# A change to a kernel

A Trainium2 kernel in raw Bass. Each change is traced through the code before it is run; then its result is given, and at the end why.

## The inputs

From the reference program:

~~~python
D_MODEL = 1024
BATCH = 1
SEQ = 1024
DEPTH = 1
CHUNK = 64
CONV_CH = D_MODEL // 2
CONV_WIDTH = 31
RET_HEADS = 8
RET_DV = (D_MODEL // 2) // RET_HEADS
RET_DK = RET_DV // 2
D_MIX = CONV_CH + RET_HEADS * RET_DV
N_MEM = 256
XATTN_HEADS = 4
XATTN_HEAD_DIM = D_MODEL // XATTN_HEADS
D_FF = 4 * D_MODEL
ROPE_BASE = 10000.0
EPS = 1e-6
IN_SPLITS = (CONV_CH, CONV_CH, RET_HEADS * RET_DK, RET_HEADS * RET_DK, RET_HEADS * RET_DV, RET_HEADS * RET_DV)
D_IN = sum(IN_SPLITS)
GRID_W = 64
CTX_LEN = 256
N_HEADS = 8
N_KV_HEADS = 2
HEAD_DIM = 64
GQA_GROUP = N_HEADS // N_KV_HEADS
ATT_WIDTH = N_HEADS * HEAD_DIM
KV_WIDTH = N_KV_HEADS * HEAD_DIM
CONV_WIDTH_2 = D_MODEL - ATT_WIDTH
CONV_GROUPS = 8
CONV_K = 3
WINDOW = 128
BLOCK = 128
ROPE_THETA = 10000.0
N_EXPERTS = 16
EC_CAPACITY_FACTOR = 2
D_EXPERT = 1024
IN_WIDTH = ATT_WIDTH + 2 * KV_WIDTH + 3 * CONV_WIDTH_2
_drawn_inputs = setup_inputs
def setup_inputs(seed=0):
    out = dict(first_inputs(seed))
    for name, value in second_inputs(seed + 1).items():
        if name != "x":
            out[name + "_2"] = value
    return out
def setup_inputs(seed=0):
    import zlib
    import numpy as np
    out = dict(_drawn_inputs(seed))
    spreads = {}
    factors = {'norm_mix_w': 2.868,
     'conv_b': 3.204,
     'conv_ln_w': 5.297,
     'conv_ln_b': 6.616,
     'ret_gn_w': 6.232,
     'norm_xattn_w': 8.0,
     'norm_mem_w': 8.0,
     'norm_mlp_w': 3.073,
     'ctx_2': 3.867,
     'b_ada_2': 4.615,
     'sink_2': 8.0,
     'g_ffn_2': 3.066}
    for name, (base, spread) in spreads.items():
        noise = np.random.default_rng([zlib.crc32(name.encode()), seed]).standard_normal(out[name].shape)
        drawn = base * np.exp(spread * noise) if base else spread * noise
        out[name] = __import__('jax').numpy.asarray(drawn.astype(out[name].dtype))
    for name, factor in factors.items():
        out[name] = (out[name] * factor).astype(out[name].dtype)
    return out
~~~

## The kernel

This version passes the check below. Parts that the changes do not touch are left out, as marked.

~~~python
from contextlib import ExitStack
import numpy as np
import concourse.bass as bass
from concourse import mybir
from concourse.alu_op_type import AluOpType as ALU
ACT = mybir.ActivationFunctionType
F32 = mybir.dt.float32
F32R = mybir.dt.float32r
BF16 = mybir.dt.bfloat16
I32 = mybir.dt.int32
U32 = mybir.dt.uint32
AX = mybir.AxisListType.X
P = 128
S = 1024
D = 1024
NT = S // P
KT = D // P
CC = 512
TAPS = 31
HALF_TAPS = 10
CONV_OPS = 4 * TAPS + 2 * HALF_TAPS
# ... lines 22 to 30 left out
NE, CAP = 16, 128
# ... lines 32 to 34 left out
CI = 0
CO = CI + P
CF = CO + P
CM = CF + 16
CC2 = CM + 2 * P
CSEL = CC2 + 2 * NT * 32
CPERS = CSEL + 8
# ... lines 42 to 56 left out
    tok = np.arange(S)
# ... lines 58 to 77 left out
def build(nc, x, mem, positions, norm_mix_w, w_in, conv_w, conv_b, conv_ln_w, conv_ln_b, ret_gn_w, w_out,
# ... lines 79 to 86 left out
    K = 1024
    O_RAW, O_WH, O_WL = BASE, BASE + 16 * K, BASE + 32 * K
    O_AH, O_AL = BASE + 48 * K, BASE + 80 * K
    O_R = BASE + 112 * K
    O_S = O_R + 80 * K + 512
    O_T = O_S + 7 * K + 256
    def at(name, shape, dt, off):
        return nc.alloc_sbuf_tensor_at(name, shape, dt, offset=off)
# ... lines 95 to 97 left out
    AH = at("act_hi", [P, 8, S], F32R, O_AH)
    AL = at("act_lo", [P, 8, S], F32R, O_AL)
    X = at("x_tokens", [P, NT, D], F32, O_R + 48 * K + 512)
# ... lines 101 to 104 left out
    CST = at("consts_sb", [P, CPERS], F32, o); o += CPERS * 4
    SS = at("sum_squares", [P, 64], F32, o); o += 256
    SD = at("root_mean_square", [P, 64], F32, o); o += 256
    RS = at("rms_scale", [P, 64], F32, o); o += 256
# ... lines 109 to 115 stand in the diff
    assert o <= O_T, (o, O_T)
    IDN = CST[:, CI:CI + P]
    ONESM = CST[:, CO:CO + P]
    COS2 = CST[:, CC2:CC2 + NT * 32].rearrange("p (t f) -> p t f", t=NT)
    SIN2 = CST[:, CC2 + NT * 32:CC2 + 2 * NT * 32].rearrange("p (t f) -> p t f", t=NT)
    U = at("conv_in", [P, 4, S + PADT], F32, O_R)
    YC = at("conv_out", [P, 4, S], F32, O_R + 16 * K + 512)
# ... lines 123 to 125 left out
    SQ = at("conv_squares", [P, 4, S], F32, O_R)
    CH = at("conv_hi", [P, 4, S], F32R, O_R + 16 * K + 512)
# ... lines 128 to 177 left out
    GF = at("gain_row_final", [P, D], F32, O_T + 4 * K)
# ... lines 179 to 195 left out
    assert o <= O_S
    P2 = at("w_probs", [P, 2, 640], F32, O_T)
    OTN = at("w_out_T", [P, 512], F32, O_T + 5 * K)
    PT4 = at("w_probs_T", [P, 2, 5, 4, P], F32, O_R + 8 * K)
    GT1 = at("gate_row1", [P, D], F32, O_R)
# ... lines 201 to 216 stand in the diff
    EW = [at(f"expert_w{i}", [P, 4, D], F32, O_WH + 16 * K * i) for i in range(6)]
    XS = at("expert_rows", [P, D], F32, O_R + 24 * K)
    XTH = at("expert_rows_T_hi", [P, 8, P], F32R, O_R + 28 * K)
    XTL = at("expert_rows_T_lo", [P, 8, P], F32R, O_T)
    EWH = [at(f"expert_w_hi{i}", [P, 4, D], F32R, a) for i, a in enumerate((O_RAW, O_R + 32 * K + 512, O_R + 64 * K + 512, O_R + 4 * K))]
    EWL = [at(f"expert_w_lo{i}", [P, 4, D], F32R, O_WH + 16 * K * i) for i in range(4)]
# ... lines 223 to 231 left out
    BK = [PAIR[i // 2][:, 512 * (i % 2):512 * (i % 2 + 1)] for i in range(8)]
    with ExitStack() as stack:
        def sem(name):
            return stack.enter_context(nc.semaphore(name))
        w_raw = [sem("w_raw0"), sem("w_raw1")]
        w_hi, w_ready, w_used = sem("w_hi_made"), sem("w_ready"), sem("w_used")
# ... lines 238 to 240 left out
        cst_in, x_in, vec_in, gain_in = sem("cst_in"), [sem(f"x_and_expert_w_in{t}") for t in range(NT)], sem("vec_in"), sem("gain_in")
        dve_link, act_link, pool_link = sem("dve_link"), sem("act_link"), sem("pool_link")
        links = {"dve": 0, "act": 0, "pool": 0}
        def dlink(ins):
            links["dve"] += 1
            ins.then_inc(dve_link, 1)
            nc.vector.wait_ge(dve_link, links["dve"])
# ... lines 248 to 305 left out
        def sp_load(b, half, src, width=512, when=None):
# ... lines 307 to 336 left out
        def tok(t):
            return slice(t * P, (t + 1) * P)
        def gemm_tokens(b, n0, lo=0, hi=NT, before=None, after=None, lhs=None, rhs_cols=(0, 512), lhs_k=None):
# ... lines 340 to 358 left out
        def gemm_features(b, n0, before=None, after=None, off=0):
# ... lines 360 to 401 left out
        def norm_hi(i, dst):
            for hb in range(2):
                q = 2 * i + hb
                nc.scalar.wait_ge(nm_tp, q + 1)
                nc.scalar.activation(dst[:, 4 * hb:4 * hb + 4, :], BK[4 + q % 4][:, :].rearrange("p (c n) -> p c n", c=4),
                                     ACT.Copy).then_inc(nm_hi, 1)
        def norm_lo(i, hi, dst):
            for hb in range(2):
                q = 2 * i + hb
                nc.vector.wait_ge(nm_hi, q + 1)
                nc.vector.tensor_tensor(dst[:, 4 * hb:4 * hb + 4, :],
                                        BK[4 + q % 4][:, :].rearrange("p (c n) -> p c n", c=4),
                                        hi[:, 4 * hb:4 * hb + 4, :], ALU.subtract).then_inc(nm_lo, 1)
# ... lines 415 to 447 left out
        def residual_dve(b, n0, ni, gain_count, loaded=None):
            for half in range(2):
                if half == 1:
                    nc.vector.wait_ge(gain_in, gain_count)
                for t in range(NT):
# ... lines 453 to 459 left out
                    nc.vector.tensor_tensor(xs, xs, acc(n), ALU.add).then_inc(acc_dve, 1)
# ... lines 461 to 470 left out
        ADA_COLS = 6 * D // 512
        ADA_BOTH = 2
# ... lines 473 to 483 stand in the diff
            sem(s) for s in ("ret_y_gated", "ret_sq", "ret_var", "ret_sd", "ret_yn", "ret_ty", "ret_hi", "ret_lo"))
        ret_gg, ret_in = sem("ret_gate_gained"), sem("ret_consts_in")
        ln_mean, ln_d, ln_sq, ln_var, ln_sd, ln_rstd, ln_yn, ln_silu, ln_hi, ln_lo = (
            sem("ln_" + s) for s in ("mean", "d", "sq", "var", "sd", "rstd", "yn", "silu", "hi", "lo"))
        x2_in = [sem(f"x_again{t}") for t in range(NT)]
        rows_in = sem("mem_and_ctx_rows_in")
        xa_s, xa_m, xa_e, xa_p, xa_t, xa_pt, xa_o, xa_hi, xa_lo = (
            sem("xa_" + s) for s in ("scores", "max", "exp", "probs", "probs_T", "copied", "out", "hi", "lo"))
        u_sq, u_hi, u_lo = sem("hidden_squared"), sem("hidden_hi_made"), sem("hidden_lo_made")
        mod_in, gain_made = sem("mod_rows_in"), sem("gain_made")
# ... lines 494 to 509 stand in the diff
        W_SPLIT = 4 * (B_W2 + 2)
        ex_xt, ex_xc, ex_g, ex_sg, ex_u, ex_he, ex_ht, ex_hc, ex_d, ex_y, ex_gv = (
            sem("ex_" + s) for s in ("rows_T", "rows_copied", "gate", "silu", "up", "hidden", "hidden_T", "hidden_copied",
# ... lines 513 to 518 left out
        def _(sp):
            sp.dma_start(GAIN[:, :], norm_mix_w.partition_broadcast(P)).then_inc(cst_in, 16)
            for t in range(NT):
                sp.dma_start(X[:, t, :], x[0, tok(t), :]).then_inc(x_in[t], 16)
                if t == 0:
                    sp.dma_start(CST[:, :], consts).then_inc(cst_in, 16)
# ... lines 525 to 543 left out
            with sp.Fori(0, NFB - 1) as f:
                for half in range(2):
                    sp.wait_ge(w_ready, f * 8 + 4 * B_ML + 2 * (half + 1))
                    sp.dma_start(two_rows(half), down_piece(f, half)).then_inc(w_raw[half], 16)
                for half in range(2):
                    sp.wait_ge(w_ready, f * 8 + 4 * (B_ML + 1) + 2 * (half + 1))
                    sp.dma_start(raw[:, half, :, :], up_piece(f + 1, half)).then_inc(w_raw[half], 16)
            for half in range(2):
                sp.wait_ge(w_ready, 4 * (B_I2 - 2) + 2 * (half + 1))
# ... lines 553 to 560 left out
            def load_expert(e, m, half, when=None):
                slot = 2 * m + half
                if when is not None:
                    sp.wait_ge(frees[slot], when)
# ... lines 565 to 569 left out
                sp.dma_start(EW[slot][:, :, :], src.rearrange("(k p) n -> p k n", p=P)).then_inc(ew_in[slot], 16)
# ... lines 571 to 593 left out
        def _(pool):
            def row(dst, src, s):
                nc.gpsimd.dma_start(dst, src.partition_broadcast(dst.shape[0])).then_inc(s, 16)
# ... lines 597 to 657 left out
            def mod_store(f, i):
                pool.wait_ge(mod_made, 2 * (f - 1) + (i + 1))
                pool.sem_inc(pool_link, 1)
                pool.dma_start(mod_d[:, bass.ds(1024 * (f - 1) + 512 * i, 512)], MODB[:, i, :],
                               accum_op=ALU.add).then_inc(mod_out[i], 16)
# ... lines 663 to 687 left out
            row(GC[:, :], g_mix_2[0], rows_in)
            row(SHC[:, :], mod_d[1, 0:D], rows_in)
# ... lines 690 to 692 left out
            row(RT2[:, :, :].rearrange("p a n -> p (a n)"), mod_d[1, D:2 * D], rows_in)
            pool.wait_ge(x_saved, 16 * NT)
            pool.wait_ge(nm_xn, N_CTX)
            pool.memset(KZ4[64:128, 0:4:2, :], 0.0).then_inc(kz_zero, 1)
            pool.memset(KZ4[0:64, 1:4:2, :], 0.0).then_inc(kz_zero, 1)
            pool.wait_ge(acc_ready, T_KV + 10)
            pool.memset(U2[:, :, 0:S + 2:S + 1], 0.0).then_inc(u2_pad, 1)
# ... lines 700 to 706 stand in the diff
                pool.dma_start(X[:, t, :], xsave_d[tok(t), :]).then_inc(x2_in[t], 16)
            pool.dma_start(WR[:, :, :], w_router_2[0].rearrange("(k p) n -> p k n", p=P)).then_inc(wr_in, 16)
            for t in range(NT):
                pool.wait_ge(x3_new, t + 1)
                pool.dma_start(acc_d[tok(t), :], X[:, t, :]).then_inc(x3_out, 16)
# ... lines 712 to 728 stand in the diff
                    continue
                if e == NE - 1:
                    pool.indirect_dma_start(XZ[:, :], None, acc_d[:, :], bass.IndirectOffsetOnAxis(ap=GI[:, e:e + 1], axis=0)).then_inc(xs_in, 16)
                    continue
                pool.wait_ge(ex_y, e + 2)
                pool.indirect_dma_start(acc_d[:, :], bass.IndirectOffsetOnAxis(ap=GI[:, e:e + 1], axis=0), YE[:, :], None,
                                        compute_op=ALU.add).then_inc(y_out, 16)
                pool.wait_ge(y_out, 16 * e + 16)
                pool.sem_inc(y_free, 1)
            pool.wait_ge(fin_out, 16 * NT)
            pool.wait_ge(pl_x, 8 + NT + 1)
            pool.indirect_dma_start(out[0], bass.IndirectOffsetOnAxis(ap=GI[:, NE - 1:NE], axis=0), XZ[:, :], None).then_inc(y_out, 16)
            pool.wait_ge(y_out, 16 * NE)
        @block.scalar
        def _(act):
# ... lines 744 to 753 left out
            act.wait_ge(c_tp, 1)
            act.activation(CS[:, :, :], BK[2][:, 0:16].rearrange("p (a k) -> p a k", a=2), ACT.Silu).then_inc(c_silu, 1)
# ... lines 756 to 765 left out
            act.wait_ge(trig, 1)
            act.activation(CS1[:, :, :, :], ANK[:, :, :, :], ACT.Sin).then_inc(trig, 1)
# ... lines 768 to 939 left out
            def rot_copy(r):
                act.wait_ge(rt_tp, r + 1)
                ps = BK[4 + r % 4]
                if r < 8:
                    act.activation(QT2[:, :, tok(r)], ps.rearrange("p (c n) -> p c n", c=4), ACT.Copy).then_inc(rt_cp, 1)
                    return
                act.wait_ge(kz_zero, 2)
# ... lines 947 to 950 left out
                act.activation(KZ4[64:128, 1, i_], ps[64:128, P:2 * P], ACT.Copy).then_inc(rt_cp, 1)
# ... lines 952 to 959 left out
            for m in range(8):
                if m == 0:
                    act.wait_ge(u2_pad, 1)
# ... lines 963 to 966 left out
                act.activation(U2[:, c, 1 + h * 512:1 + (h + 1) * 512], acc(T_CG + m), ACT.Copy).then_inc(acc_act, 1)
# ... lines 968 to 970 left out
            for c in range(4):
                act.activation(AH[:, 4 + c, :], C2[:, c, :], ACT.Copy).then_inc(c2_hi, 1)
            act.wait_ge(c2_lo, 4)
            for v in range(64 + 15):
# ... lines 975 to 988 left out
                if v >= 11 and (v - 11) % 8 == 0 and v < 64 + 11:
# ... lines 990 to 993 left out
                    act.activation(RLT[:, :], BK[6 + (t + 1) % 2][:, :], ACT.Copy).then_inc(at_rb, 1)
                if v >= 15 and (v - 15) % 8 == 0 and v < 64 + 15:
                    t = (v - 15) // 8
                    act.wait_ge(at_on, t + 1)
                    act.activation(AH[:, 0:4, tok(t)], OTN[:, :].rearrange("p (c n) -> p c n", c=4), ACT.Copy).then_inc(at_hi, 1)
            split_hi(B_W2 + 1)
            def router_exp(t):
# ... lines 1001 to 1009 stand in the diff
                    act.wait_ge(nm_tp, q + 1)
                    if t >= 2 and hb == 0:
                        act.wait_ge(rt_r, t - 1)
                    act.activation(HTR[:, t % 2, 4 * hb:4 * hb + 4, :], BK[4 + q % 2].rearrange("p (c n) -> p c n", c=4),
                                   ACT.Copy).then_inc(nm_hi, 1)
            for t in range(NT + 4):
                if 1 <= t <= NT:
                    h2_copy(t - 1)
                if t < NT:
                    act.wait_ge(x3_new, t + 1)
                    if t >= 2:
                        act.wait_ge(h2_out[t % 2], 16 * (t // 2))
                    elif t == 0:
                        act.wait_ge(gain_made, 3)
# ... lines 1024 to 1031 stand in the diff
                    act.activation(EWH[slot][:, 2 * j:2 * j + 2, :], EW[slot][:, 2 * j:2 * j + 2, :], ACT.Copy).then_inc(w_hi, 1)
            def expert_rows_hi(e):
                act.wait_ge(ex_xt, e + 1)
                act.activation(XTH[:, :, :], PAIR[3][:, :].rearrange("p (c n) -> p c n", c=8), ACT.Copy).then_inc(ex_xc, 1)
            expert_w_hi(0, 0)
            for n in range(2):
                act.wait_ge(h2_out[n], 16 * (NT // 2))
# ... lines 1039 to 1045 stand in the diff
                act.wait_ge(ex_g, e + 1)
                if not first:
                    act.wait_ge(ex_he, e)
                act.activation(SG[:, :], PAIR[0][:, :], ACT.Silu).then_inc(ex_sg, 1)
# ... lines 1050 to 1056 left out
                act.activation(HTE[:, :, :], PAIR[3][:, :].rearrange("p (c n) -> p c n", c=8), ACT.Copy).then_inc(ex_hc, 1)
# ... lines 1058 to 1064 left out
            act.wait_ge(ex_y, NE + 2)
            plain_stats(8 + NT, XZ[:, :], JB)
        @block.vector
        def _(dve):
            dve.wait_ge(cst_in, 32)
            for t in range(NT):
# ... lines 1071 to 1075 left out
                if t == 5:
                    dve.wait_ge(vec_in, 16 * 9)
                    dve.wait_ge(c_tp, 2)
                    dve.tensor_copy(VT[:, :, :], BK[3][:, 64:212].rearrange("p (c r) -> p c r", c=4)).then_inc(vt_sb, 1)
# ... lines 1080 to 1082 left out
            dve.tensor_copy(MKB[:, :, :], CST[:, CM:CM + 2 * P].rearrange("p (a n) -> p a n", a=2)).then_inc(vt_sb, 1)
            def angles():
# ... lines 1085 to 1106 left out
                dve.tensor_copy(POSF[:, 0:1], POS[:, 0:1]).then_inc(trig, 1)
# ... lines 1108 to 1118 left out
            def conv_tap(c, halves):
                j = taps_done[c][halves[0]]
                lo, n = 512 * halves[0], 512 * len(halves)
# ... lines 1122 to 1293 left out
            def ada_piece(f, i, both, first=False):
# ... lines 1295 to 1300 left out
                for k in (kk, kk + 1):
                    for v in vs:
# ... lines 1303 to 1305 left out
                        else:
                            dve.wait_ge(ada_n, done + (len(vs) * (k - 1) + v + 1))
                            ins = dve.scalar_tensor_tensor(out=sums, in0=w, scalar=CS[:, v, k:k + 1], in1=sums,
# ... lines 1309 to 1411 left out
            for j in range(3):
                for c in range(4):
                    if j == 0:
                        i_ = dve.tensor_scalar(C2[:, c, :], U2[:, c, 0:S], VT[:, c, 34:35], None, ALU.mult)
                    else:
                        dve.wait_ge(c2_n, 4 * (j - 1) + c + 1)
                        i_ = dve.scalar_tensor_tensor(out=C2[:, c, :], in0=U2[:, c, j:j + S], scalar=VT[:, c, 34 + j:35 + j],
                                                      in1=C2[:, c, :], op0=ALU.mult, op1=ALU.add)
                    i_.then_inc(c2_n, 1)
            dve.wait_ge(c2_n, 12)
# ... lines 1422 to 1428 left out
            for c in range(4):
                dve.wait_ge(c2_hi, c + 1)
                dve.tensor_tensor(AL[:, 4 + c, :], C2[:, c, :], AH[:, 4 + c, :], ALU.subtract).then_inc(c2_lo, 1)
            for v in range(64 + 16):
                if 2 <= v <= 65 and v % 2 == 1:
                    probs_copy(v - 2, dve.tensor_copy, dve, at_c)
                if v < 64:
# ... lines 1436 to 1441 left out
                    if h == 7:
                        dve.wait_ge(at_m, v + 1)
                        dve.tensor_tensor(ES2[:, 8 * t:8 * t + 8], NM2[:, 8 * t:8 * t + 8], SINK[:, :], ALU.add).then_inc(at_sx, 1)
                if v >= 9 and (v - 9) % 8 == 0 and v < 64 + 9:
# ... lines 1446 to 1449 left out
                    dlink(dve.reciprocal(ls, ls))
                    if t >= 1:
                        dve.wait_ge(at_rt, t)
                    dve.tensor_copy(RLX[:, :, :, :], ls.rearrange("p (c a) -> p c a", a=2).unsqueeze(3).to_broadcast([P, 4, 2, AD])
# ... lines 1454 to 1458 left out
                    dve.tensor_tensor(OTN[:, :], BK[6 + t % 2][:, :], RLT[:, :], ALU.mult).then_inc(at_on, 1)
                if v >= 16 and (v - 16) % 8 == 0 and v < 64 + 16:
                    t = (v - 16) // 8
# ... lines 1462 to 1467 stand in the diff
            dve.wait_ge(gain_made, 3)
            def router_max(t):
                dve.wait_ge(rt_r, t + 1)
                dlink(dve.tensor_reduce(RST[:, 2, t:t + 1], BK[6 + t % 2][:, 0:NE], AX, ALU.max))
                dve.tensor_scalar(RST[:, 0, t:t + 1], RST[:, 2, t:t + 1], -1.0, None, ALU.mult).then_inc(rt_m, 1)
# ... lines 1473 to 1482 stand in the diff
                            split_lo(B_W2 + 1)
                        n = T_W2 + 8 * half + t
# ... lines 1485 to 1490 left out
                        i_ = dve.tensor_tensor(xs, xs, tmp, ALU.add)
                        if half == 1:
                            i_.then_inc(x3_new, 1)
                        else:
                            dlink(i_)
                    if half == 1:
                        if t < NT:
                            norm_rows(N_EXP + t, X[:, t, :], shift=SHIFT)
# ... lines 1499 to 1519 stand in the diff
                if not first:
                    dve.wait_ge(ex_ht, e)
                dve.tensor_tensor(HE[:, :], SG[:, :], PAIR[1][:, :], ALU.mult).then_inc(ex_he, 1)
            def expert_y(e1):
                dve.wait_ge(ex_y, e1)
                dve.tensor_copy(GVC[:, :], GV[:, bass.ds(e1 - 1, 1)] if not isinstance(e1, int) else GV[:, e1 - 1:e1]).then_inc(ex_gv, 1)
# ... lines 1526 to 1528 left out
                dve.scalar_tensor_tensor(out=YE[:, :], in0=PAIR[2][:, :], scalar=GVC[:, 0:1], in1=GT2[:, :], op0=ALU.mult,
                                         op1=ALU.mult).then_inc(ex_y, 1)
            def expert_w_lo(slot, e):
                for j in range(2):
                    c = slice(2 * j, 2 * j + 2)
                    dve.wait_ge(w_hi, 8 * e + (W_SPLIT + 2 * slot + j + 1))
                    dve.tensor_tensor(EWL[slot][:, c, :], EW[slot][:, c, :], EWH[slot][:, c, :], ALU.subtract).then_inc(w_ready, 1)
            def expert_rows_lo(e):
                dve.wait_ge(ex_xc, e + 1)
                dve.tensor_tensor(XTL[:, :, :], PAIR[3][:, :].rearrange("p (c n) -> p c n", c=8), XTH[:, :, :],
                                  ALU.subtract).then_inc(ex_xl, 1)
            def expert_dve(e, first=False, more=True):
                if more:
                    expert_w_lo(0, e + 1)
                expert_hidden(e, first)
                if more:
                    expert_w_lo(1, e + 1)
                    expert_rows_lo(e + 1)
                    expert_w_lo(2, e + 1)
# ... lines 1548 to 1557 stand in the diff
            expert_y(NE - 1)
            expert_hidden(NE - 1)
            dve.wait_ge(ex_y, NE)
            dve.tensor_copy(GVC[:, :], GV[:, NE - 1:NE]).then_inc(ex_gv, 1)
            dve.wait_ge(ex_gv, NE)
            dve.wait_ge(gain_in, 64)
# ... lines 1564 to 1566 left out
            for half in range(2):
                cols = slice(512 * half, 512 * (half + 1))
# ... lines 1569 to 1571 left out
                dve.tensor_tensor(XZ[:, cols], XZ[:, cols], YE[:, cols], ALU.add).then_inc(ex_y, 1)
            plain_rows(8 + NT, XZ[:, :])
        @block.tensor
        def _(pe):
# ... lines 1576 to 1579 left out
            pe.transpose(BK[2][:, 0:16], C8[:, :], CST[0:16, CI:CI + 16]).then_inc(c_tp, 1)
            for c in range(4):
                m = pe.transpose(BK[3][:, 64 + 37 * c:64 + 37 * (c + 1)], VEC[:, c * P:(c + 1) * P], CST[0:37, CI:CI + 37])
            m.then_inc(c_tp, 1)
            for i, (c, part, h) in enumerate(CONV_ORDER):
# ... lines 1585 to 1587 left out
                if i == 2:
                    pe.wait_ge(c_silu, 1)
                if i == 3:
                    pe.wait_ge(vt_sb, 1)
# ... lines 1592 to 1595 left out
                for k in range(8):
                    if i % 8 == 0 and k % 2 == 0:
                        pe.wait_ge(w_ready, 4 * b + k // 2 + 1)
# ... lines 1599 to 1631 left out
            def ret_sum(t):
                if t >= 1:
# ... lines 1634 to 1637 left out
                    for g in range(2):
                        pe.matmul(BK[7][:, 256 * g:256 * (g + 1)], QX[:, t % 2, g, :], STATE[:, g, :], start=(g == 0), stop=False,
                                  skip_group_check=True)
# ... lines 1641 to 1683 left out
            def mixed_lhs(t):
                def hi(k):
                    return (CH if k < 4 else AH)[:, k, tok(t)]
                def lo(k):
# ... lines 1688 to 1839 left out
            pe.wait_ge(rt_cp, 18)
            pe.wait_ge(acc_dve, freed(T_BG + 7)[1])
            for v in range(64 + 11):
# ... lines 1843 to 1875 left out
                if 6 <= v <= 69:
# ... lines 1877 to 1887 left out
                    for n in range(part + more * (part > 0), part + more + 1):
                        for par in range(2):
                            m = pe.matmul(BK[6 + t % 2][64 * par:64 * par + 64, 256 * kv:256 * kv + 256],
                                          V2[:, keys[n], 64 * kv:64 * kv + 64], PT4[:, g % 2, n, par:4:2, :], start=(n == 0),
                                          stop=(n == len(keys) - 1), skip_group_check=True)
                    if part == 3:
                        m.then_inc(at_o, 1)
            pe.wait_ge(at_lo, 8)
            pe.wait_ge(c2_lo, 4)
            gemm_tokens(B_W2, T_W2)
# ... lines 1898 to 1925 stand in the diff
                    m = pe.transpose(PAIR[3][:, k * P:(k + 1) * P], XS[:, k * P:(k + 1) * P], IDN)
                m.then_inc(ex_xt, 1)
            def product(pair, lhs, slot, e, full, half_done):
                for k in range(8):
                    if k % 4 == 0:
                        pe.wait_ge(ew_in[slot + k // 4], 16 * e + 32)
                    for half in range(2):
                        m = pe.matmul(PAIR[pair][:, 512 * half:512 * (half + 1)], lhs[:, k, :],
                                      EW[slot + k // 4][:, k % 4, 512 * half:512 * (half + 1)], start=(k == 0), stop=(k == 7))
# ... lines 1935 to 1937 left out
            def split_product(pair, slot, e, full, half_done):
                for k in range(8):
                    w = slot + k // 4
                    if k % 2 == 0:
                        pe.wait_ge(w_ready, 8 * e + (W_SPLIT + 2 * slot + k // 2 + 1))
                    for half in range(2):
                        c = slice(512 * half, 512 * (half + 1))
                        m = mm3(PAIR[pair][:, c], XTH[:, k, :], XTL[:, k, :], EWH[w][:, k % 4, c], EWL[w][:, k % 4, c], k == 0, k == 7)
# ... lines 1946 to 1958 stand in the diff
                pe.wait_ge(ex_y, e1)
                product(2, HTE, 4, e1 - 1, ex_d, ew_half[2])
            def hidden_T(e, copies):
                pe.wait_ge(ex_he, e + 1)
                pe.wait_ge(ex_xl, copies)
                for k in range(8):
                    m = pe.transpose(PAIR[3][:, k * P:(k + 1) * P], HE[:, k * P:(k + 1) * P], IDN)
# ... lines 1966 to 1972 stand in the diff
            with pe.Fori(1, NE - 1) as e:
                gate_up(e)
                pe.wait_ge(ex_hc, e)
# ... lines 1976 to 1978 left out
            pe.wait_ge(ex_xl, NE)
            pe.wait_ge(ex_sg, NE - 1)
            split_product(0, 0, NE - 1, ex_g, ew_half[0])
            down(NE - 1)
            pe.wait_ge(ex_he, NE - 1)
            split_product(1, 2, NE - 1, ex_u, ew_half[1])
            hidden_T(NE - 1, NE)
            pe.wait_ge(ex_hc, NE)
            pe.wait_ge(ex_y, NE)
# ... lines 1988 to 2010 left out
~~~

## The check

Each version is built for the chip and then run in the instruction-level simulator with its race detector on. The run must end, and the outputs must be finite and agree with the reference within bounds. A version can fail by a data race, a semaphore race, a deadlock, NaN or inf, wrong values, a read of memory that it has not written, or a refusal by the build. The simulator fills memory that was never written with NaN and refuses most reads of bytes that still belong to an earlier tile.

## Change 1, to the kernel above

~~~diff
--- before.py
+++ after.py
@@ -109,7 +109,9 @@
     VT = at("vectors_T", [P, 4, 37], F32, o); o += 608
     CS = at("silu_c", [P, 2, 8], F32, o); o += 64
     IDB = at("identity_bf16", [P, P], BF16, o); o += 256
-    MKB = at("masks_bf16", [P, 2, P], BF16, o); o += 512
+    MKB = at("masks_bf16", [P, 2, P], BF16, o)
+    TRI = at("ones_to_column", [P, P], BF16, o)
+    ONEB = at("ones_bf16", [P, P], BF16, o + 256); o += 512
     SINK = at("sink_row", [P, 8], F32, o); o += 32
     NSINK = at("minus_sink", [P, 8], F32, o); o += 32
     EPSC = at("eps_col", [P, 1], F32, o); o += 32
@@ -201,16 +203,28 @@
     SCT = at("scale_row", [P, D], F32, O_R + 4 * K)
     T1 = at("gated", [P, 2, 512], F32, O_T)
     HTR = at("router_in_T", [P, 2, 8, P], F32, O_R + 8 * K)
-    WR = at("router_w", [P, 8, NE], F32, O_R + 16 * K + 512)
-    o = O_R + 17 * K
+    o = O_R + 20 * K
+    WR = at("router_w", [P, 8, NE], F32, o); o += 512
     RST = at("router_stats", [P, 4, 8], F32, o); o += 128
     REX = at("router_exp", [P, 2, NE], F32, o); o += 128
-    AFF = at("affinity", [P, 2, NE], F32, o); o += 128
-    AFT = at("affinity_T", [NE, S], F32, o); o += 4096
-    TV = at("top_values", [NE, CAP], F32, o); o += 512
-    TI = at("top_index", [NE, CAP], U32, o); o += 512
-    TIF = at("top_index_f32", [NE, CAP], F32, o); o += 512
-    assert o <= O_R + 24 * K
+    SOT = at("slot_of_token", [P, NT, NE], F32, o); o += 512
+    RSEL = at("token_and_gate", [P, NT, NE, 5], BF16, o); o += 1280
+    IOTA = at("slot_numbers", [P, CAP], F32, o); o += 512
+    GGS = at("chosen", [P, NE, 5], F32, o); o += 320
+    TIDF = at("chosen_token", [P, NE], F32, o); o += 64
+    GVT = at("chosen_gate", [P, NE], F32, o); o += 64
+    assert o <= O_R + 23 * K + 512
+    o = O_R + 28 * K
+    AFFALL = at("affinity", [P, NT, 32], F32, o); o += 1024
+    LST = at("affinity_lists", [P, 2 * P], F32, o)
+    SOP = at("slot_parts", [P, 2, NT, NE], F32, o); o += 1024
+    SRT = at("sorted_lists", [P, CAP], F32, o); o += 512
+    MRG = at("other_list", [P, CAP], F32, o); o += 512
+    GRST = at("gate_rest", [P, NT, NE], F32, O_R + 62 * K + 512)
+    MSK = at("chosen_masks", [P, 2, NT, NE], BF16, o)
+    BIT = at("merged_lists", [P, 2, CAP], F32, o); o += 1024
+    assert o <= O_R + 32 * K
+    OHB = at("one_hot", [P, 6, NT, CAP], BF16, O_R + 52 * K + 512)
     GV = at("gates", [P, NE], F32, O_R + 23 * K + 512)
     GI = at("token_of_slot", [P, NE], U32, O_R + 23 * K + 576)
     GVC = at("gate_now", [P, 1], F32, O_R + 23 * K + 640)
@@ -473,11 +487,11 @@
         ada_in = [sem("ada_in0"), sem("ada_in1")]
         bias_in, mod_made, mod_out = sem("bias_in"), sem("mod_made"), [sem("mod_out0"), sem("mod_out1")]
         ada_n, ada_free, ada_acc = sem("ada_products"), sem("ada_piece_used"), sem("ada_acc")
-        c_tp, c_silu = sem("c_transposed"), sem("c_silu")
-        vt_sb = sem("vectors_ready")
+        c_tp, c_silu = sem("c_transposed"), sem("c_silu_then_masks")
+        vt_sb = sem("vectors_then_ones_ready")
         pad_done = sem("pad_done")
-        trig = sem("trig_ready")
-        conv_n = sem("conv_ops")
+        trig = sem("trig_then_token_gates_ready")
+        conv_n = sem("conv_ops_then_one_hot")
         ret_tp, ret_qx, ret_k, ret_kz = sem("ret_qk_T"), sem("ret_q_decayed"), sem("ret_k_copied"), sem("ret_kz")
         ret_s, ret_st, ret_y, ret_kv, ret_state = (sem(s) for s in ("ret_s", "ret_masked", "ret_y_sum", "ret_kv_sum", "ret_state_new"))
         ret_yg, ret_sq, ret_var, ret_sd, ret_yn, ret_ty, ret_hi, ret_lo = (
@@ -494,16 +508,17 @@
         wr_in, gt2_in = sem("router_w_in"), sem("gate_row2_in")
         pl_sq, pl_sd, pl_x = sem("final_sum"), sem("final_rms"), sem("final_rows")
         x_saved = sem("x_saved")
-        rt_tp, rt_cp, kz_zero = sem("rot_transposed"), sem("rot_copied"), sem("k_zeroed")
-        u2_pad, c2_n, c2_hi, c2_lo = sem("short_conv_pad"), sem("short_conv_ops"), sem("short_conv_hi"), sem("short_conv_lo")
+        rt_tp, rt_cp, kz_zero = sem("rot_transposed"), sem("rot_copied"), sem("k_zeroed_then_slots")
+        u2_pad, c2_n, c2_hi, c2_lo = sem("short_conv_pad_then_token_tiles"), sem("short_conv_ops_then_chosen"), sem("short_conv_hi"), sem("short_conv_lo")
         at_s, at_m, at_e, at_t, at_c, at_ca, at_o = (
             sem("wa_" + s) for s in ("scores", "max", "exp", "probs_T", "copied_dve", "copied_act", "out_T"))
         at_sx, at_es, at_rl, at_rt, at_rb, at_on, at_hi, at_lo = (
             sem("wa_" + s) for s in ("sink_sum", "sink_exp", "inverse", "inverse_T", "inverse_copied", "normed", "hi", "lo"))
         h2_out, x3_out = [sem("h2_out0"), sem("h2_out1")], sem("x3_out")
-        x3_new, rt_r, rt_m, rt_e, rt_a, rt_at, rt_ac = (
-            sem("router_" + s) for s in ("x", "sum", "max", "exp", "aff", "aff_T", "aff_copied"))
-        tk, tk_tp, tk_out = sem("topk"), sem("topk_T"), sem("topk_out")
+        x3_new, rt_r, rt_m, rt_e, rt_a, rt_at = (
+            sem("router_" + s) for s in ("x", "sum", "max", "exp", "aff", "aff_T"))
+        tk, tk_tp, tk_out = sem("smallest_chosen"), sem("smallest_chosen_T"), sem("chosen_out")
+        sel_c, sel_r, sel_m, sel_p, oh_made, oh_done = vt_sb, trig, c_silu, kz_zero, conv_n, c2_n
         ew_in, ew_half = x_in[:6], [sem(f"expert_w_half{i}") for i in range(3)]
         xs_in, y_out, y_free = sem("expert_rows_in"), sem("expert_out_stored"), sem("expert_out_free")
         ex_xl = sem("ex_rows_lo")
@@ -700,7 +715,10 @@
             pool.wait_ge(c2_lo, 4)
             row(GT1[:, :], mod_d[0, 2 * D:3 * D], mod_in)
             row(SCT[:, :], mod_d[0, 4 * D:5 * D], mod_in)
+            pool.memset(AFFALL[:, :, :], -1.0).then_inc(u2_pad, 1)
             pool.wait_ge(at_lo, 8)
+            for t in range(NT):
+                pool.memset(RSEL[:, t, :, 0], float(P * t)).then_inc(u2_pad, 1)
             row(GAIN[:, :], g_ffn_2[0], mod_in)
             row(SHIFT[:, :], mod_d[0, 3 * D:4 * D], mod_in)
             for t in range(NT):
@@ -712,17 +730,36 @@
                 pool.wait_ge(nm_xn, N_EXP + t + 1)
                 pool.dma_start(h2_d[tok(t), :], XN[:, t % 2, :]).then_inc(h2_out[t % 2], 16)
             row(GT2[:, :], mod_d[0, 5 * D:6 * D], gt2_in)
+            def first_w_lo(slot):
+                for j in range(2):
+                    c = slice(2 * j, 2 * j + 2)
+                    pool.wait_ge(w_hi, W_SPLIT + 2 * slot + j + 1)
+                    pool.tensor_tensor(EWL[slot][:, c, :], EW[slot][:, c, :], EWH[slot][:, c, :], ALU.subtract).then_inc(w_ready, 1)
             pool.wait_ge(x3_out, 16 * NT)
+            pool.wait_ge(rt_a, NT)
+            aff = AFFALL[:, :, 0:NE]
+            pool.tensor_copy(RSEL[:, :, :, 2], aff).then_inc(sel_r, 1)
+            pool.wait_ge(sel_r, 3)
+            pool.tensor_tensor(GRST[:, :, :], aff, RSEL[:, :, :, 2], ALU.subtract).then_inc(sel_r, 1)
+            pool.wait_ge(sel_r, 4)
+            pool.tensor_copy(RSEL[:, :, :, 3], GRST[:, :, :]).then_inc(sel_r, 1)
+            pool.wait_ge(sel_r, 5)
+            pool.tensor_tensor(RSEL[:, :, :, 4], GRST[:, :, :], RSEL[:, :, :, 3], ALU.subtract).then_inc(sel_r, 1)
+            first_w_lo(0)
+            first_w_lo(1)
             for n in range(2):
                 pool.wait_ge(h2_out[n], 16 * (NT // 2))
-            pool.wait_ge(tk_out, 1)
-            row(GF[:, :], g_final_2, gain_in)
             pool.sem_inc(y_free, 1)
             def gather(e):
                 pool.indirect_dma_start(XS[:, :], None, h2_d[:, :], bass.IndirectOffsetOnAxis(ap=GI[:, e:e + 1], axis=0)).then_inc(xs_in, 16)
+            pool.wait_ge(tk_out, 1)
             gather(0)
+            row(GF[:, :], g_final_2, gain_in)
+            first_w_lo(2)
+            first_w_lo(3)
             for e in range(-2, NE):
                 if e < NE - 3:
+                    pool.wait_ge(tk_out, 2 if e < 1 else 3)
                     pool.wait_ge(ex_xt, e + 3)
                     gather(e + 3)
                 if e < 0:
@@ -1001,9 +1038,6 @@
                 act.wait_ge(rt_m, t + 1)
                 act.activation(REX[:, t % 2, :], BK[6 + t % 2][:, 0:NE], ACT.Exp, bias=RST[:, 0, t:t + 1],
                                accum_out=RST[:, 1, t:t + 1]).then_inc(rt_e, 1)
-            def router_copy(t):
-                act.wait_ge(rt_at, t + 1)
-                act.activation(AFT[:, tok(t)], BK[6 + t % 2][0:NE, P:2 * P], ACT.Copy).then_inc(rt_ac, 1)
             def h2_copy(t):
                 for hb in range(2):
                     q = 2 * (N_EXP + t) + hb
@@ -1024,8 +1058,6 @@
                     norm_stats(N_EXP + t, X[:, t, :])
                 if 2 <= t < NT + 2:
                     router_exp(t - 2)
-                if 3 <= t < NT + 3:
-                    router_copy(t - 3)
             def expert_w_hi(slot, e):
                 act.wait_ge(ew_in[slot], 16 * e + 32)
                 for j in range(2):
@@ -1039,7 +1071,6 @@
             expert_w_hi(1, 0)
             act.wait_ge(x3_out, 16 * NT)
             expert_w_hi(2, 0)
-            act.wait_ge(tk_out, 1)
             expert_w_hi(3, 0)
             expert_rows_hi(0)
             def expert_act(e, more=True, first=False):
@@ -1462,6 +1493,8 @@
                     dve.wait_ge(at_hi, t + 1)
                     dve.tensor_tensor(AL[:, 0:4, tok(t)], OTN[:, :].rearrange("p (c n) -> p c n", c=4), AH[:, 0:4, tok(t)],
                                       ALU.subtract).then_inc(at_lo, 1)
+            dve.memset(ONEB[:, :], 1.0)
+            dve.tensor_scalar(TRI[:, :], CST[:, CM + P:CM + 2 * P], 0.0, None, ALU.is_lt).then_inc(sel_c, 1)
             dve.wait_ge(mod_in, 64 + 64)
             dve.scalar_tensor_tensor(out=GAIN[:, :], in0=SCT[:, :], scalar=1.0, in1=GAIN[:, :], op0=ALU.add,
                                      op1=ALU.mult).then_inc(gain_made, 1)
@@ -1473,10 +1506,13 @@
             def router_norm(t):
                 dve.wait_ge(rt_e, t + 1)
                 dlink(dve.reciprocal(RST[:, 3, t:t + 1], RST[:, 1, t:t + 1]))
-                if t >= 2:
-                    dve.wait_ge(rt_at, t - 1)
-                dve.tensor_scalar(AFF[:, t % 2, :], REX[:, t % 2, :], RST[:, 3, t:t + 1], None, ALU.mult).then_inc(rt_a, 1)
+                dve.tensor_scalar(AFFALL[:, t, 0:NE], REX[:, t % 2, :], RST[:, 3, t:t + 1], None, ALU.mult).then_inc(rt_a, 1)
             for half in range(2):
+                if half == 1:
+                    dve.wait_ge(u2_pad, 2 + NT)
+                    dve.wait_ge(sel_c, 4)
+                    dve.tensor_scalar(IOTA[:, :], BK[7][:, 0:P], 1.0, None, ALU.add)
+                    dve.tensor_copy(RSEL[:, :, :, 1], BK[7][:, P:P + 1].unsqueeze(2).to_broadcast([P, NT, NE]))
                 for t in range(NT + (4 if half else 0)):
                     if t < NT:
                         if t == 7 and half == 0:
@@ -1499,21 +1535,52 @@
                         if 2 <= t < NT + 2:
                             router_max(t - 2)
                             router_norm(t - 2)
-            dve.wait_ge(rt_ac, 8)
+            dve.wait_ge(rt_at, 1)
             for r in range(CAP // 8):
-                v8 = TV[:, 8 * r:8 * r + 8]
-                dlink(dve.max(out=v8, in_=AFT[:, :]))
-                indexed = dve.max_index(out=TI[:, 8 * r:8 * r + 8], in_max=v8, in_values=AFT[:, :])
+                v8 = SRT[:, 8 * r:8 * r + 8]
+                lst = LST[:, :] if r else BK[4][:, 0:2 * P]
+                dlink(dve.max(out=v8, in_=lst))
                 if r < CAP // 8 - 1:
-                    dlink(dve.match_replace(out=AFT[:, :], in_to_replace=v8, in_values=AFT[:, :], imm_value=-1.0))
-            dlink(indexed)
-            dve.tensor_copy(TIF[:, :], TI[:, :]).then_inc(tk, 1)
+                    dlink(dve.match_replace(out=LST[:, :], in_to_replace=v8, in_values=lst, imm_value=-1.0))
+            dve.tensor_copy(MRG[0:32, :], SRT[64:96, ::-1])
+            dlink(dve.tensor_copy(MRG[32:64, :], SRT[96:128, ::-1]))
+            dlink(dve.tensor_tensor(BIT[0:64, 0, :], SRT[0:64, :], MRG[0:64, :], ALU.max))
+            for n, dist in enumerate((64, 32, 16, 8, 4, 2, 1)):
+                a, b = (BIT[0:64, i, :].rearrange("p (b a d) -> p b a d", a=2, d=dist) for i in (n % 2, 1 - n % 2))
+                dve.tensor_tensor(b[:, :, 0, :], a[:, :, 0, :], a[:, :, 1, :], ALU.max)
+                dlink(dve.tensor_tensor(b[:, :, 1, :], a[:, :, 0, :], a[:, :, 1, :], ALU.min))
+            dlink(dve.tensor_copy(MRG[0:32, :], BIT[32:64, 1, ::-1]))
+            dlink(dve.tensor_tensor(BIT[0:32, 0, :], BIT[0:32, 1, :], MRG[0:32, :], ALU.max))
+            dlink(dve.tensor_reduce(SRT[0:32, 0:1], BIT[0:32, 0, :], AX, ALU.min))
+            dve.tensor_copy(MRG[0:32, :], SRT[0:32, 0:1].to_broadcast([32, CAP])).then_inc(tk, 1)
             dve.wait_ge(tk_tp, 1)
-            dve.tensor_copy(GV[:, :], BK[6][:, 0:NE])
-            dve.tensor_copy(GI[:, :], BK[6][:, 64:64 + NE]).then_inc(tk_out, 1)
-            dve.wait_ge(tk_out, 1)
-            dve.sem_inc(ex_y, 1)
-            dve.wait_ge(gt2_in, 16)
+            least = BK[5][:, 0:NE].unsqueeze(1).to_broadcast([P, NT, NE])
+            dve.tensor_tensor(MSK[:, 0, :, :], AFFALL[:, :, 0:NE], least, ALU.is_gt)
+            dve.tensor_tensor(MSK[:, 1, :, :], AFFALL[:, :, 0:NE], least, ALU.is_equal).then_inc(sel_m, 1)
+            dve.wait_ge(sel_p, 3)
+            dlink(dve.tensor_tensor(SOP[:, :, :, :], BK[5][:, 256:512].rearrange("p (a t e) -> p a t e", a=2, e=NE), MSK[:, :, :, :],
+                                    ALU.mult))
+            dlink(dve.tensor_tensor(SOT[:, :, :], SOP[:, 0, :, :], SOP[:, 1, :, :], ALU.add))
+            dve.wait_ge(x3_out, 16 * NT)
+            def one_hot(e):
+                if e >= 6:
+                    dve.wait_ge(oh_done, 12 + e - 5)
+                dve.tensor_tensor(OHB[:, e % 6, :, :], SOT[:, :, e].unsqueeze(2).to_broadcast([P, NT, CAP]),
+                                  IOTA[:, :].unsqueeze(1).to_broadcast([P, NT, CAP]), ALU.is_equal).then_inc(oh_made, 1)
+            def chosen(lo, hi, bank):
+                dve.wait_ge(oh_done, 12 + hi)
+                dlink(dve.tensor_copy(GGS[:, lo:hi, :], BK[bank][:, 5 * lo:5 * hi].rearrange("p (e n) -> p e n", n=5)))
+                dlink(dve.tensor_tensor(TIDF[:, lo:hi], GGS[:, lo:hi, 0], GGS[:, lo:hi, 1], ALU.add))
+                dve.tensor_copy(GI[:, lo:hi], TIDF[:, lo:hi]).then_inc(tk_out, 1)
+                dlink(dve.tensor_tensor(GVT[:, lo:hi], GGS[:, lo:hi, 2], GGS[:, lo:hi, 3], ALU.add))
+                dlink(dve.tensor_tensor(GV[:, lo:hi], GVT[:, lo:hi], GGS[:, lo:hi, 4], ALU.add))
+            one_hot(0)
+            chosen(0, 1, 4)
+            for e in range(1, 4):
+                one_hot(e)
+            chosen(1, 4, 5)
+            one_hot(4)
+            one_hot(5)
             def expert_hidden(e, first=False):
                 dve.wait_ge(ex_sg, e + 1)
                 dve.wait_ge(ex_u, e + 1)
@@ -1548,10 +1615,13 @@
                     expert_w_lo(3, e + 1)
                 if not first:
                     expert_y(e)
-            expert_w_lo(0, 0)
             expert_rows_lo(0)
-            for slot in range(1, 4):
-                expert_w_lo(slot, 0)
+            for e in range(6, NE):
+                one_hot(e)
+            chosen(4, NE, 4)
+            dve.sem_inc(ex_y, 1)
+            dve.wait_ge(gt2_in, 16)
+            dve.wait_ge(w_ready, W_SPLIT + 8)
             expert_dve(0, first=True)
             with dve.Fori(1, NE - 1) as e:
                 expert_dve(e)
@@ -1898,28 +1968,50 @@
             def router(t):
                 pe.wait_ge(nm_hi, 2 * (N_EXP + t) + 2)
                 if t >= 2:
-                    pe.wait_ge(rt_ac, t - 1)
+                    pe.wait_ge(rt_e, t - 1)
                 else:
                     pe.wait_ge(wr_in, 16)
                 for k in range(8):
                     m = pe.matmul(BK[6 + t % 2][:, 0:NE], HTR[:, t % 2, k, :], WR[:, k, :], start=(k == 0), stop=(k == 7))
                 m.then_inc(rt_r, 1)
-            def aff_transpose(t):
-                pe.wait_ge(rt_a, t + 1)
-                pe.transpose(BK[6 + t % 2][0:NE, P:2 * P], AFF[:, t % 2, :], IDN).then_inc(rt_at, 1)
             def route(t):
                 if 1 <= t <= NT:
                     norm_transpose(N_EXP + t - 1, banks=2, free=nm_hi)
                 if 2 <= t < NT + 2:
                     router(t - 2)
-                if 3 <= t < NT + 3:
-                    aff_transpose(t - 3)
+            pe.wait_ge(sel_c, 3)
+            pe.matmul(BK[7][:, 0:P], ONEB[:, :], TRI[:, :], start=True, stop=True)
+            pe.matmul(BK[7][:, P:P + 1], TRI[:, :], ONEB[:, 0:1], start=True, stop=True).then_inc(sel_c, 1)
             gemm_tokens(B_W2 + 1, T_W2 + 8, after=route)
-            for t in range(NT, NT + 3):
+            for t in range(NT, NT + 2):
                 route(t)
+            pe.wait_ge(rt_a, NT)
+            pe.transpose(BK[4][:, 0:P], AFFALL[:, 0:4, :].rearrange("p t e -> p (t e)"), IDN)
+            pe.transpose(BK[4][:, P:2 * P], AFFALL[:, 4:8, :].rearrange("p t e -> p (t e)"), IDN).then_inc(rt_at, 1)
             pe.wait_ge(tk, 1)
-            pe.transpose(BK[6][:, 0:NE], TV[:, :], CST[0:NE, CI:CI + NE])
-            pe.transpose(BK[6][:, 64:64 + NE], TIF[:, :], CST[0:NE, CI:CI + NE]).then_inc(tk_tp, 1)
+            pe.transpose(BK[5][:, 0:32], MRG[0:32, :], CST[0:32, CI:CI + 32]).then_inc(tk_tp, 1)
+            pe.wait_ge(sel_m, 2)
+            slots = BK[5][:, 256:512].rearrange("p (a t e) -> p a t e", a=2, e=NE)
+            marks = MSK[:, :, :, :].rearrange("p a t e -> p (a t e)")
+            pe.matmul(BK[5][:, 256:512], TRI[:, :], marks, start=True, stop=False)
+            for t in range(NT):
+                pe.matmul(slots[:, 1, :, :], ONEB[:, :], MSK[:, 0, t, :].unsqueeze(1).to_broadcast([P, NT, NE]),
+                          start=False, stop=False, skip_group_check=True)
+            for t in range(NT - 1):
+                for a in range(2):
+                    pe.matmul(slots[:, a, t + 1:NT, :], ONEB[:, :], MSK[:, a, t, :].unsqueeze(1).to_broadcast([P, NT - 1 - t, NE]),
+                              start=False, stop=False, skip_group_check=True)
+            m = pe.matmul(BK[5][:, 256:512], IDB[:, :], marks, start=False, stop=True)
+            m.then_inc(sel_p, 1)
+            def chosen_of(e):
+                pe.wait_ge(oh_made, CONV_OPS + e + 1)
+                bank = 5 if 1 <= e < 4 else 4
+                for t in range(NT):
+                    m = pe.matmul(BK[bank][:, 5 * e:5 * e + 5], OHB[:, e % 6, t, :], RSEL[:, t, e, :], start=(t == 0), stop=(t == NT - 1))
+                m.then_inc(oh_done, 1)
+            pe.wait_ge(sel_r, 6)
+            for e in range(6):
+                chosen_of(e)
             def rows_T(e):
                 pe.wait_ge(xs_in, 16 * e + 16)
                 for k in range(8):
@@ -1946,13 +2038,11 @@
                     if k == 3:
                         m.then_inc(half_done, 1)
                 m.then_inc(full, 1)
-            def gate_up(e, first=False):
+            def gate_up(e):
                 pe.wait_ge(ex_xl, e + 1)
-                if not first:
-                    pe.wait_ge(ex_sg, e)
+                pe.wait_ge(ex_sg, e)
                 split_product(0, 0, e, ex_g, ew_half[0])
-                if not first:
-                    pe.wait_ge(ex_he, e)
+                pe.wait_ge(ex_he, e)
                 split_product(1, 2, e, ex_u, ew_half[1])
             def down(e1):
                 pe.wait_ge(ex_hc, e1)
@@ -1966,7 +2056,11 @@
                 m.then_inc(ex_ht, 1)
             pe.wait_ge(tk_out, 1)
             rows_T(0)
-            gate_up(0, first=True)
+            pe.wait_ge(ex_xl, 1)
+            split_product(0, 0, 0, ex_g, ew_half[0])
+            for e in range(6, NE):
+                chosen_of(e)
+            split_product(1, 2, 0, ex_u, ew_half[1])
             pe.wait_ge(ex_xl, 1)
             rows_T(1)
             hidden_T(0, 2)
~~~

### Trace

1. The diff in order.
 - Constants: TRI and ONEB overlay the 512 bytes of MKB.
 - Router buffers: WR moves to O_R+20K; RST to GVT follow it; AFFALL, LST/SOP, SRT, MRG and BIT/MSK take O_R+28K..32K; GRST is at 62.5K; OHB is at 52.5K.
 - Semaphores: vt_sb, trig, c_silu, kz_zero, conv_n, c2_n are reused as sel_c, sel_r, sel_m, sel_p, oh_made, oh_done; rt_ac goes.
 - Pool: memsets of AFFALL and RSEL, a gate split into RSEL, `first_w_lo`, moved GF load, new tk_out waits.
 - Scalar: router_copy and one tk_out wait go.
 - Vector: TRI, ONEB, IOTA, four-list top-k with merge, masks, one-hot, `chosen`; first weight remainders move to Pool.
 - Tensor: BK7 counts, BK4 transposes, BK5 slot sums, `chosen_of` in banks 4 and 5.

2. Space. Low block: 20K + 512+128+128+512+1280+512+320+64+64 = 20K+3520, limit 20K+3584. High block: 1024+1024+512+512+1024 = 4096, ending at 32K exactly. MSK is 512 bytes inside BIT. OHB is 6·2048 = 12K, ending at 64.5K, where EWH[2] begins. All fit.

3. Is MKB dead when TRI is written? The writes follow the Vector loop, whose last trips wait `at_hi`, which follows at_on and at_o for all eight tiles. The score matmuls precede these. Closed. sel_c: printed vt_sb increments give 2, TRI makes 3, the second BK7 matmul makes 4; waits are 3 and 4. ONEB's memset precedes TRI on the FIFO Vector engine.

4. TRI content. `CST[:, CM + P:CM + 2 * P]` below zero gives TRI[k,j]. The filling lines are left out. A strict k<j gives BK7[:,0:P]=j, IOTA=j+1, and TRI.T@ones = p; the added `IDB` product makes ranks inclusive, 1..128. This is consistent, and fits a next-block window mask with partition as query (key > query masked), but the diagonal is not printed.

5. Does the router overwrite BK7 before Vector reads it? `router(1)` writes BK7 after nm_hi of tile 1, whose rows come from Vector's half 1, behind the IOTA and RSEL reads. Ordered. Earlier BK7 use ended with at_on; PE waits at_lo 8.

6. RSEL and PT4. PT4 spans 8K..28K, so RSEL, WR and IOTA lie on it. Pool's RSEL memsets and the WR DMA follow `pool.wait_ge(at_lo, 8)`; Vector's IOTA follows its own loop. u2_pad: 1, then AFFALL 2, then eight memsets: 10 = 2+NT. AFFALL's memset, however, comes after c2_lo 4 only, while attention still runs. PT4 ends at 28K exactly, where AFFALL begins; what else occupied 28K..29K is declared in omitted lines. No printed reader lies there.

7. Router waits. `router(t)` waits rt_e ≥ t-1, so exp of t-2 is done, and rt_e follows rt_m, so the max read is done too. t=2: rt_e 1; t=7: rt_e 6. Removing aff_transpose leaves `range(NT, NT + 2)`, which covers router(6) and router(7). No remaining printed wait names rt_ac.

8. Top-k. AFFALL is padded with -1 to 32 columns, so each transpose gives 128 partitions: four lists of 256 per expert. r=0 reads BK4, and match_replace writes all of LST; r=1..14 work in place; r=15 only takes max. Each v8 is linked. The first merge pairs partitions 0..63 with reversed 64..127, leaving bitonic data in BIT 0. Seven stages alternate 0→1, 1→0, ending at n=6 in BIT 1, which the next copy reads. Rows 32..63 reversed merge into 0..31; the minimum of the maxima is the 128th value. Two-input operations all start at partition 0, so the Trainium skill's hang condition for two SBUF inputs in different quadrants is not met.

9. Masks and slots. BK5[:,0:32] is a transpose of the threshold; the skill's PSUM page says transposes write uncast, so `is_equal` finds the threshold value. MSK overwrites BIT after a linked reduce. sel_m 1→2, wait 2. The first slot matmul's start clears bank 5's bits, not data, and Vector has already read the threshold. Later matmuls add totals: greater-than counts to every equal slot, earlier tiles to later tiles, then the element itself. SOT is 0 for an unchosen token, and IOTA begins at 1. Ties past 128 match no slot. sel_p: two memsets, then 3; the wait is 3.

10. Gates on Pool. Printed trig increments give 2, then 3, 4, 5, 6 with a wait between each producer and consumer. GRST lies in X tile 3, and Pool waits x3_out 128 first. Does OHB slot 5 (62.5K) hit GRST? PE waits sel_r 6 before `chosen_of(0)`, and one_hot(5) follows oh_done 16. Closed.

11. One-hot ring. oh_made counts from CONV_OPS = 124+20 = 144; whether conv_n stops at 144 depends partly on omitted lines. oh_done starts at 12, as `dve.wait_ge(c2_n, 12)` shows. one_hot(6) waits 13, chosen_of(0), the previous user of slot 0; one_hot(15) waits 22, chosen_of(9), slot 3. Right.

12. Banks. chosen(0) reads BK4; PE's next BK4 write, e=4, needs one_hot(4), issued after chosen(1,4). BK5 is read after oh_done 16. chosen(4,16) reads BK4 after 28. `down` waits ex_y 1, raised after the linked copies. No collision.

13. Does the sequence lock? Pool: first_w_lo(0), (1) need scalar's w_hi for slots 0 and 1, which does not wait on tk_out. Then tk_out 1, gather(0). PE: chosen_of(0..5), rows_T(0), split_product(0); Vector: expert_rows_lo(0), one_hot(6..15). Split_product(1) needs Pool's slots 2 and 3, issued after gather(0). Gathers 1..3 need tk_out 2, gather 4 needs 3. No cycle. w_ready: Pool adds 8 after rt_a; Vector waits W_SPLIT+8 before adding its own.

14. EWH[3] at 4K..20K without tk_out: HTR is finished once router_exp(7) has run (rt_r 8, rt_m 8), SCT once gain_made. WR now lies above it. XTH over AFFALL and MSK waits ex_xt 1, after tk_out 1, which follows sel_r 6, sel_p and SOT. Closed.

15. SG is written by scalar as soon as ex_g 1, while PE still reads OHB in chosen_of(6..). Does SG lie in 52.5K..64.5K? Its address is in omitted lines; OHB leaves exactly 4K free at 48.5K. HE is written by Vector after chosen(4,16), so it is safe wherever it lies. GI column 0 is read by gather(0) while columns 1..3 are written: disjoint.

16. Weighing: no printed line shows a fault. The riskiest new access is OHB beside early expert buffers; HE is closed by `chosen(4, NE, 4)` preceding `expert_dve(0, first=True)`, and SG rests on an unprinted address. The next risks are the address under AFFALL and the mask's diagonal. The forecast is a pass, with a data race the main alternative.

Verdict before the run: it passes the check (chance of passing: 77 in 100).

### Result

The version passed the check. It also gave the right result on a Trainium2 chip.

## Why change 1 passed

A near version failed with a data race:

~~~text
RaceCondition: Single-core race (core 0)
WRITE(affinity_155) without proper synchronization with prior op WRITE(affinity_155) which is Pool instruction #148, but this WRITE is only synchronized with Pool instructions through #145.
Prior Instruction I-678 :  PL Memset out=[dt.float32@affinity_155_set:[[256, 128], [1, 256]]] mode=Const constant=3212836864 
[cut]
~~~

From that version to this one (the hunks that bear on the fault; 3 others are left out):

~~~diff
--- before.py
+++ after.py
@@ -716,8 +716,8 @@
             row(GT1[:, :], mod_d[0, 2 * D:3 * D], mod_in)
             row(SCT[:, :], mod_d[0, 4 * D:5 * D], mod_in)
-            pool.memset(AFFALL[:, :, :], -1.0)
+            pool.memset(AFFALL[:, :, :], -1.0).then_inc(u2_pad, 1)
             pool.wait_ge(at_lo, 8)
             for t in range(NT):
-                pool.memset(RSEL[:, t, :, 0], float(P * t))
+                pool.memset(RSEL[:, t, :, 0], float(P * t)).then_inc(u2_pad, 1)
             row(GAIN[:, :], g_ffn_2[0], mod_in)
             row(SHIFT[:, :], mod_d[0, 3 * D:4 * D], mod_in)
@@ -1510,7 +1510,8 @@
             for half in range(2):
                 if half == 1:
+                    dve.wait_ge(u2_pad, 2 + NT)
                     dve.wait_ge(sel_c, 4)
-                    dve.tensor_copy(IOTA[:, :], BK[7][:, 0:P])
-                    dve.tensor_scalar(RSEL[:, :, :, 1], BK[7][:, P:P + 1].unsqueeze(2).to_broadcast([P, NT, NE]), -1.0, None, ALU.add)
+                    dve.tensor_scalar(IOTA[:, :], BK[7][:, 0:P], 1.0, None, ALU.add)
+                    dve.tensor_copy(RSEL[:, :, :, 1], BK[7][:, P:P + 1].unsqueeze(2).to_broadcast([P, NT, NE]))
                 for t in range(NT + (4 if half else 0)):
                     if t < NT:
~~~

The version holds because the Vector engine waits for the Pool fills before it writes affinities.

`pool.memset(AFFALL[:, :, :], -1.0).then_inc(u2_pad, 1)` fills all 8·32 = 256 columns. Later `dve.tensor_scalar(AFFALL[:, t, 0:NE], ...)` in `router_norm` writes 16 columns per tile of the same bytes.

In the near version that memset raised no semaphore. Its message names `affinity_155`, Pool instruction #148 and constant 3212836864, which is -1.0, so the prior operation is this memset. The later write was synchronized with Pool only through #145. The printed part does not name the second write; it is likely the `router_norm` write.

`dve.wait_ge(mod_in, 64 + 64)` does not help, although the GAIN and SHIFT loads are issued after the memset on the Pool queue. Issuing a later DMA does not show that an earlier compute instruction finished; the message decides that here.

Now the count closes it: the padding memset gives 1, AFFALL 2, the eight RSEL memsets 10. `dve.wait_ge(u2_pad, 2 + NT)` asks for 10, and stands before the second half, where `router_norm` runs. The rule comes from the message and from the PSUM page of the Trainium skill: an increment on the producing engine instruction fires at its completion.

The trace in hindsight. The forecast was right. Step 6 is false in one place: it said that what else occupied 28K..29K is declared in omitted lines and that no printed reader lies there, but `YC` and `CH` are printed at O_R+16K+512 with 16K each, so they cover those bytes, and `mixed_lhs` reads `CH`. The other steps hold. Step 6 came nearest to the deciding place: it counted `u2_pad` to 10 = 2+NT, but never tied that wait to the `router_norm` write of AFFALL, and turned instead to what else occupied 28K..29K. Step 16 named OHB as the riskiest access, which is not where the near version failed. Steps 4, 6, 11 and 15 rested partly on left-out lines: the mask's filling, the region under AFFALL, the final `conv_n` count and the address of SG. The pass shows that none of these failed the check; the values on the mask's diagonal and SG's address are still not printed. The correct result on the chip is a separate observation for this version; the near version on a chip is not run.

To carry over. When a buffer is pre-filled on Pool and later partly overwritten by the Vector engine, check that something orders the overwrite behind the fill, such as a semaphore that the fill itself, or a Pool compute instruction after it, raises and that the Vector engine waits for; a wait on a DMA issued later from the Pool queue did not order it here.
